# A change to a kernel

A Trainium2 kernel in Tile for eight cores. Each change is traced through the code before it is run; then its result is given, and at the end why.

## The inputs

From the reference program:

~~~python
D_MODEL = 1024
BATCH = 1
SEQ = 1024
DEPTH = 1
CHUNK = 64
Q_BLOCK = 128
MIX_WIDTH = D_MODEL
GLA_WIDTH = MIX_WIDTH // 2
DSA_WIDTH = MIX_WIDTH - GLA_WIDTH
GLA_HEADS = 4
GLA_DV = GLA_WIDTH // GLA_HEADS
GLA_DK = GLA_DV // 2
GLA_QK = GLA_HEADS * GLA_DK
GLA_LOWRANK = 16
GLA_TAU = 16.0
DSA_HEADS = 8
DSA_DH = DSA_WIDTH // DSA_HEADS
IDX_HEADS = 8
IDX_DIM = 64
TOPK_MAX = 256
D_FF = 2816
LN_EPS = 1e-5
RMS_EPS = 1e-6
DEEPNORM_ALPHA = (2.0 * DEPTH) ** 0.25
DEEPNORM_BETA = (8.0 * DEPTH) ** -0.25
IN_SPLITS = (GLA_QK, GLA_QK, GLA_WIDTH, GLA_WIDTH, GLA_LOWRANK,
             DSA_WIDTH, DSA_WIDTH, DSA_WIDTH, IDX_HEADS * IDX_DIM, IDX_DIM, IDX_HEADS)
IN_TOTAL = 2 * GLA_QK + 2 * GLA_WIDTH + GLA_LOWRANK + 3 * DSA_WIDTH + IDX_HEADS * IDX_DIM + IDX_DIM + IDX_HEADS
kernel_name = "hymba_gla_dsa_macaron_deepnorm"
_drawn_inputs = setup_float32
def setup_float32(seed: int = 0) -> dict:
    key = jax.random.key(0)
    ks = jax.random.split(key, 17)
    nrm = lambda k, shape, fan_in, gain=1.0: jax.random.normal(k, shape, jnp.float32) * (gain * fan_in ** -0.5)
    return {
        "x": jax.random.normal(ks[0], (BATCH, SEQ, D_MODEL), jnp.float32),
        "w_in": nrm(ks[1], (DEPTH, D_MODEL, IN_TOTAL), D_MODEL),
        "w_gla_a2": nrm(ks[2], (DEPTH, GLA_LOWRANK, GLA_QK), GLA_LOWRANK),
        "b_gla_a": 0.1 * jax.random.normal(ks[3], (DEPTH, GLA_QK), jnp.float32),
        "gla_norm_g": 1.0 + 0.02 * jax.random.normal(ks[4], (DEPTH, GLA_DV), jnp.float32),
        "w_out": nrm(ks[5], (DEPTH, MIX_WIDTH, D_MODEL), MIX_WIDTH, DEEPNORM_BETA),
        "ffn1_w_gu": nrm(ks[6], (DEPTH, D_MODEL, 2 * D_FF), D_MODEL),
        "ffn1_w_down": nrm(ks[7], (DEPTH, D_FF, D_MODEL), D_FF, DEEPNORM_BETA),
        "ffn2_w_gu": nrm(ks[8], (DEPTH, D_MODEL, 2 * D_FF), D_MODEL),
        "ffn2_w_down": nrm(ks[9], (DEPTH, D_FF, D_MODEL), D_FF, DEEPNORM_BETA),
        "ln1_g": 1.0 + 0.02 * jax.random.normal(ks[10], (DEPTH, D_MODEL), jnp.float32),
        "ln1_b": 0.02 * jax.random.normal(ks[11], (DEPTH, D_MODEL), jnp.float32),
        "ln2_g": 1.0 + 0.02 * jax.random.normal(ks[12], (DEPTH, D_MODEL), jnp.float32),
        "ln2_b": 0.02 * jax.random.normal(ks[13], (DEPTH, D_MODEL), jnp.float32),
        "ln3_g": 1.0 + 0.02 * jax.random.normal(ks[14], (DEPTH, D_MODEL), jnp.float32),
        "ln3_b": 0.02 * jax.random.normal(ks[15], (DEPTH, D_MODEL), jnp.float32),
    }
def setup_float32(seed=0):
    import zlib
    import numpy as np
    out = dict(_drawn_inputs(seed))
    spreads = {}
    factors = {'b_gla_a': 6.666,
     'gla_norm_g': 24.136,
     'ln2_g': 2.863,
     'ln2_b': 2.716,
     'ln3_g': 8.246,
     'ln3_b': 8.229}
    for name, (base, spread) in spreads.items():
        noise = np.random.default_rng([zlib.crc32(name.encode()), seed]).standard_normal(out[name].shape)
        drawn = base * np.exp(spread * noise) if base else spread * noise
        out[name] = __import__('jax').numpy.asarray(drawn.astype(out[name].dtype))
    for name, factor in factors.items():
        out[name] = (out[name] * factor).astype(out[name].dtype)
    return out
def setup_inputs():
    return {k: jnp.asarray(v).astype(jnp.bfloat16) for k, v in setup_float32(0).items()}
~~~

## The kernel

This version passes the check below. Parts that the changes do not touch are left out, as marked.

~~~python
import numpy as np
from concourse import mybir, bass
from concourse.libnrt import PhysicalAddress, get_dma_mask_from_physical, logical_to_physical_core_id
BF = mybir.dt.bfloat16
F16 = mybir.dt.float16
F32 = mybir.dt.float32
ALU = mybir.AluOpType
ACT = mybir.ActivationFunctionType
AX = mybir.AxisListType
ALPHA = 2.0 ** 0.25
LN_EPS = 1e-5
RMS_EPS = 1e-6
GQ, GK, GV, GG, GA = 0, 256, 512, 1024, 1536
DQ, DK, DV, IQ, IK, IW = 1552, 2064, 2576, 3088, 3600, 3664
FF = 2816
HF = FF // 2
CLAMP = 38.0
NBIS = 12
BIG = 2.0 ** 100
DEPTH = 3
SWAP_EV = (3, 5)
LAST = 0.125 / 2 ** (NBIS - 1)
def input_shard_spec():
    return {"x": (None, ("core_a", "core_b"), None)}
def target(arm, r):
    lg = arm.logical - arm.logical % 8 + r
    phys = logical_to_physical_core_id(lg, arm.node_id_4, trn_type="TRN2")
    pa = PhysicalAddress.from_phys(phys, node_id=arm.node_id_4)
    return dict(pid=pa.pnc, routing_id=pa.rid), get_dma_mask_from_physical(int(arm) % 128, phys)
def consts():
    import ml_dtypes
    bf = ml_dtypes.bfloat16
    ident = np.eye(128).astype(bf)
    tri = np.triu(np.ones((128, 128)))
    neg = np.zeros((16, 1024), np.float32)
    for c in range(16):
        neg[c, 64 * (c + 1):] = -1e20
    pref = np.zeros((8, 72), np.float32)
# ... lines 39 to 44 left out
def kernel(tc, ins, outs):
# ... lines 46 to 58 left out
    G = [list(range(8))]
    V, S, T, PL = nc.vector, nc.scalar, nc.tensor, nc.gpsimd
    pid = nc.sync.partition_id()
    h = pid % 2
    with tc.sbuf_pool(name="sb", bufs=1) as P, tc.sbuf_pool(name="wp", bufs=20) as WP, \
            tc.sbuf_pool(name="rot", bufs=2) as RP, \
            tc.manual_schedule(engines={mybir.EngineType.PE, mybir.EngineType.Activation,
                                        mybir.EngineType.DVE, mybir.EngineType.Pool}):
        pr = P.tile([128, 1024], BF, name="pr")
        ik_all = P.tile([128, 8, 128], BF, name="ik_all")
        kv_all = P.tile([128, 8, 1024], BF, name="kv_all")
        st_all = P.tile([128, 8, 130], F32, name="st_all")
        fin = P.tile([128, 8, 1024], BF, name="fin")
        PL.memset(fin[:, 1:8, :].rearrange("p a b -> p (a b)").bitcast(F32), 0.0)
        xs = P.tile([128, 2, 1024], BF, name="xs")
        nc.sync.dma_start(out=xs[:, 0, :], in_=x[0, bass.ds(h * 128, 128), :])
        ident = P.tile([128, 128], BF, name="ident")
        nc.scalar.dma_start(out=ident[:], in_=ident_d[:, :])
        lnp = P.tile([32, 128], BF, name="lnp")
        for i, nm in enumerate(["ln1_g", "ln1_b", "ln2_g", "ln2_b"]):
            nc.scalar.dma_start(out=lnp[8 * i:8 * i + 8, :], in_=ins[nm][0].rearrange("(k p) -> k p", p=128))
        chain = []
        def weight_dma(**kw):
            d = nc.sync.dma_start(**kw)
            if len(chain) >= DEPTH:
                tc.add_manual_dep(d.ins, chain[-DEPTH].ins.name,
                                  mybir.DependencyInfo(mybir.DependencyClass.Sync, mybir.DependencyReason.DATA),
                                  reason="queue depth")
            chain.append(d)
        def wtile():
            return WP.tile([128, 8, 256], BF, name="w")
        def load_cols(src, c0, n=256, dst=None, d0=0):
            t = dst if dst is not None else wtile()
            weight_dma(out=t[:, :, d0:d0 + n],
                              in_=src.rearrange("(k p) c -> p k c", p=128)[:, :, bass.ds(c0, n)])
            return t
        g1, u1 = [], []
        for j in range(5):
            g1.append(load_cols(gu1, h * HF + j * 256))
            if j == 0:
                nc.sync.dma_start(out=xs[:, 1, :], in_=x[0, bass.ds(128 - h * 128, 128), :])
# ... lines 100 to 102 left out
        last1 = t
        def load_rows(src, r0, nblk):
            t = wtile()
            v = t[:].rearrange("p k c -> p (k c)").rearrange("p (b c) -> p b c", c=1024)
            weight_dma(out=v[:, 0:nblk, :],
                              in_=src[bass.ds(r0, nblk * 128), :].rearrange("(b p) c -> p b c", p=128))
            return v
        neg = P.tile([128, 1024], BF, name="neg")
        posm = P.tile([128, 1024], BF, name="posm", tag="b3")
# ... lines 112 to 114 left out
        pref = P.tile([128, 72], F32, name="pref")
        nc.sync.dma_start(out=pref[:], in_=pref_d[bass.ds(pid, 1), :].partition_broadcast(128))
        tri = P.tile([128, 128], BF, name="tri")
        nc.sync.dma_start(out=tri[:], in_=tri_d[:, :])
        cum = P.tile([128, 128], F32, name="cum")
        nc.sync.dma_start(out=cum[:], in_=cum_d[:, :])
        a2 = P.tile([16, 256], BF, name="a2")
        nc.sync.dma_start(out=a2[:], in_=ins["w_gla_a2"][0])
        bgl = P.tile([1, 256], BF, name="bgl")
        nc.sync.dma_start(out=bgl[:], in_=ins["b_gla_a"][0:1, :])
        gng = P.tile([128, 128], BF, name="gng")
        nc.sync.dma_start(out=gng[:], in_=ins["gla_norm_g"][0:1, :].partition_broadcast(128))
        def bc_row(nm, tag, eng=nc.scalar):
            t = P.tile([128, 1024], BF, name=nm + "b", tag=tag)
            eng.dma_start(out=t[:], in_=ins[nm][0:1, :].partition_broadcast(128))
            return t
        d1 = []
        for j in range(6):
            n = 2 if j < 5 else 1
            v = load_rows(dn1, h * HF + j * 256, n)
            d1 += [v[:, i, :] for i in range(n)]
        wi = wtile()
# ... lines 137 to 139 left out
        dkw = [load_cols(w_in, DK + 256 * i) for i in range(2)]
        dvw = [load_cols(w_in, DV + 256 * i) for i in range(2)]
        dqw = [load_cols(w_in, DQ + 256 * i) for i in range(2)]
        gb1, bb1 = bc_row("ln1_g", "gb", nc.sync), bc_row("ln1_b", "bb", nc.sync)
        gqw = load_cols(w_in, GQ)
# ... lines 145 to 160 left out
        c004 = P.tile([128, 1], F32, name="c004")
        V.memset(c004[:], 0.004)
        c80 = P.tile([128, 1], F32, name="c80")
        V.memset(c80[:], 80.0)
        stepc = P.tile([128, NBIS, 2], F32, name="stepc")
# ... lines 166 to 169 left out
        ones = P.tile([1, 128], BF, name="ones")
        V.memset(ones[:], 1.0)
        epsl = P.tile([128, 1], F32, name="epsl")
        V.memset(epsl[:], LN_EPS)
        epsr = P.tile([128, 1], F32, name="epsr")
        V.memset(epsr[:], RMS_EPS)
        def bn_half(st, v, i):
            V.bn_stats(st[:, i, :], v[:, i * 512:(i + 1) * 512])
        def layer_z(st, v, nm, z):
            mv = P.tile([128, 2], F32, name="mv" + nm)
            V.bn_aggr(mv[:], st[:])
            r = P.tile([128, 1], F32, name="rstd" + nm)
            S.activation(r[:], mv[:, 1:2], ACT.Ln, bias=epsl[:])
            S.activation(r[:], r[:], ACT.Exp, scale=-0.5)
            for i in range(2):
                V.tensor_scalar(z[:, i * 512:(i + 1) * 512], v[:, i * 512:(i + 1) * 512], mv[:, 0:1], r[:],
                                op0=ALU.subtract, op1=ALU.mult)
        def to_T(PP, z, gb, dst):
            for g in range(2):
                ps = PP.tile([128, 8, 128], BF, name="tr")
                for k in range(4 * g, 4 * g + 4):
                    T.transpose(ps[:, k, :], z[:, k * 128:(k + 1) * 128], ident[:])
                for k in range(4 * g, 4 * g + 4):
                    gs, bs = gb[:, k:k + 1], gb[:, 8 + k:9 + k]
                    if not g:
                        S.activation(dst[:, k, :], ps[:, k, :], ACT.Identity, scale=gs, bias=bs)
                    else:
                        V.tensor_scalar(dst[:, k, :], ps[:, k, :], gs, bs, op0=ALU.mult, op1=ALU.add)
        cc_cm = tc.collective(replica_groups=G, shared_outs=[pr[:], ik_all[:], kv_all[:], st_all[:], fin[:]], sems=12)
        with cc_cm as cc:
            s_pr, s_ik, s_kv, s_st = cc.sems[0:4]
            s_fin = cc.sems[4:12]
            with tc.psum_pool(name="ps1", bufs=2) as PP:
                def mm():
                    return PP.tile([128, 512], F32, name="mm", bufs=6)
                xT = P.tile([128, 8, 256], BF, name="xT", tag="xT")
                for tk in range(2):
                    ps = PP.tile([128, 8, 128], BF, name="tr")
# ... lines 208 to 210 left out
                psl = PP.tile([128, 32], BF, name="psl", tag="tr")
                T.transpose(psl[:], lnp[:], ident[0:32, 0:32])
                lnT = P.tile([128, 32], F32, name="lnT")
                V.tensor_copy(lnT[:], psl[:])
                hT = P.tile([128, 11, 256], BF, name="hT", tag="hT")
                for j in range(11):
# ... lines 217 to 227 left out
                    sg = RP.tile([128, 256], BF, name="sg")
                    S.activation(sg[:], ps[:, 0:256], ACT.Silu)
                    V.tensor_tensor(hT[:, j, :], sg[:], ps[:, 256:512], op=ALU.mult)
                snd = P.tile([128, 1024], BF, name="snd", tag="b1")
                v1 = P.tile([128, 1024], F32, name="v1", tag="fA")
                bn1 = P.tile([128, 2, 6], F32, name="bn1")
                pre = P.tile([128, 1024], F32, name="pre", tag="fB")
                S.preload_act_table_set("natural_log_exp_and_others")
                for tk in (1, 0):
                    for nb in range(2):
                        sl = slice(nb * 512, (nb + 1) * 512)
                        ps = mm()
                        for k in range(11):
                            T.matmul(ps[:], hT[:, k, tk * 128:(tk + 1) * 128],
                                     d1[k][:, sl], start=(k == 0), stop=(k == 10))
                        if tk == 1:
                            S.activation(snd[:, sl], ps[:], ACT.Copy, scale=0.5)
                        else:
                            V.scalar_tensor_tensor(v1[:, sl], ps[:], 0.5, pre[:, sl], op0=ALU.mult, op1=ALU.add)
                            bn_half(bn1, v1, nb)
                    if tk == 1:
                        for arm in tc.SwitchCoreId([mybir.EngineType.Pool]):
                            r = arm.logical % 8
                            tg, m = target(arm, r ^ 1)
                            cc.remote_dma(pr[:], snd[:], remote_sem=s_pr, dma_engine_mask=m, **tg)
                            cc.wait_inc(s_pr, bin(m).count("1"), acquire=[pr[:]])
                        V.scalar_tensor_tensor(pre[:], xs[:, 0, :], ALPHA, pr[:], op0=ALU.mult, op1=ALU.add)
                z1 = P.tile([128, 1024], BF, name="z1", tag="b2")
                layer_z(bn1, v1, "1", z1)
                y1T = P.tile([128, 8, 128], BF, name="y1T", tag="yT")
                to_T(PP, z1, lnT[:, 0:16], y1T)
                def projT(ps, wt, c0, m=128, o=0):
                    for k in range(8):
                        T.matmul(ps[0:m, o:o + 128], wt[:, k, c0:c0 + m], y1T[:, k, :], start=(k == 0), stop=(k == 7))
                def projN(ps, w2):
                    for i, wt in enumerate(w2):
                        for k in range(8):
                            T.matmul(ps[:, i * 256:(i + 1) * 256], y1T[:, k, :], wt[:, k, :],
                                     start=(k == 0), stop=(k == 7))
                ikT = P.tile([128, 128], BF, name="ikT")
                ps = mm()
                projT(ps, wi, 0)
                V.tensor_copy(ikT[:], ps[:, 0:128])
                inc = cc.remote_dma_broadcast_einops(ik_all[:], ikT[:], remote_sem=s_ik, repeat="R p f -> S p R f")
                cc.wait_inc(s_ik, inc, acquire=[ik_all[:]])
                iqT = P.tile([128, 4, 128], BF, name="iqT")
                ps = mm()
                for b in range(4):
                    projT(ps, iqw[b // 2], (b % 2) * 128, 128, b * 128)
                S.activation(iqT[:].rearrange("p a b -> p (a b)"), ps[:], ACT.Copy)
                iw = P.tile([128, 8], F32, name="iw")
# ... lines 279 to 282 left out
                dg = P.tile([128, 8, 128], BF, name="dg", tag="b5")
                for hh in range(8):
                    V.tensor_scalar(dg[:, hh, :], ident[:], iw[:, hh:hh + 1], None, op0=ALU.mult)
                kv = P.tile([128, 1024], BF, name="kv")
                ps = mm()
                for b in range(4):
                    projT(ps, dkw[b // 2], (b % 2) * 128, 128, b * 128)
                V.tensor_copy(kv[:, 0:512], ps[:])
                ps = mm()
                projN(ps, dvw)
                S.activation(kv[:, 512:1024], ps[:], ACT.Copy)
                inc = cc.remote_dma_broadcast_einops(kv_all[:], kv[:], remote_sem=s_kv, repeat="R p f -> S p R f")
                cc.wait_inc(s_kv, inc, acquire=[kv_all[:]])
                ay1 = P.tile([128, 1024], BF, name="ay1")
                PL.tensor_tensor(ay1[:], z1[:], gb1[:], op=ALU.mult)
                PL.tensor_tensor(ay1[:], ay1[:], bb1[:], op=ALU.add)
                sc = [mm() for _ in range(2)]
                def score_raw(hh, nb):
                    hp = slice((hh % 2) * 64, (hh % 2) * 64 + 64)
                    ps = mm()
                    T.matmul(ps[:], iqT[hp, hh // 2, :], ik_all[hp, nb * 4:nb * 4 + 4, :], start=True, stop=True)
                    return ps
                sm = P.tile([128, 1024], F32, name="sm", tag="fA")
                junk = P.tile([128, 1024], F32, name="junk", tag="fB")
                mxx = P.tile([128, 2], F32, name="mxx")
                mnn = P.tile([128, 2], F32, name="mnn")
                scl = P.tile([128, 1], F32, name="scl")
                mid = P.tile([128, 1], F32, name="mid")
                def minmax(nb):
                    sl = slice(nb * 512, (nb + 1) * 512)
                    V.tensor_tensor_reduce(sm[:, sl], sc[nb][:], neg[:, sl], 1.0 / 0.49,
                                           mxx[:, 0:1] if nb else -3e38, op0=ALU.add, op1=ALU.max,
                                           accum_out=mxx[:, nb:nb + 1])
                    V.tensor_tensor_reduce(junk[:, sl], sc[nb][:], posm[:, sl], -1.0 / 0.49,
                                           mnn[:, 0:1] if nb else -3e38, op0=ALU.add, op1=ALU.max,
                                           accum_out=mnn[:, nb:nb + 1])
# ... lines 319 to 322 left out
                for i, (hh, nb) in enumerate(order):
# ... lines 324 to 327 left out
                    rl = RP.tile([128, 512], BF, name="rl", bufs=4)
# ... lines 329 to 337 left out
                V.reciprocal(scl[:], scl[:])
                V.scalar_tensor_tensor(mid[:], mnn[:, 1:2], scl[:], c004[:], op0=ALU.mult, op1=ALU.add)
                s16 = P.tile([128, 1024], F16, name="s16")
                S.activation(s16[:], sm[:], ACT.Relu, scale=scl[:], bias=mid[:])
                jk16 = P.tile([128, 1024], F16, name="jk16", tag="b4")
                tcur = P.tile([128, NBIS + 1], F32, name="tcur")
                tpm = P.tile([128, NBIS, 2], F32, name="tpm")
                acc = P.tile([128, NBIS], F32, name="acc")
                V.memset(tcur[:, 0:1], 0.25)
                def bisect(i):
                    V.tensor_scalar(jk16[:], s16[:], tcur[:, i:i + 1], -255.5, op0=ALU.is_ge, op1=ALU.add,
                                    accum_out=acc[:, i:i + 1])
                    V.tensor_scalar(tpm[:, i, :], stepc[:, i, :], tcur[:, i:i + 1], None, op0=ALU.add)
                    V.scalar_tensor_tensor(tcur[:, i + 1:i + 2], acc[:, i:i + 1], tpm[:, i, 0:1], tpm[:, i, 1:2],
                                           op0=ALU.min, op1=ALU.max)
                for i in range(NBIS):
                    bisect(i)
                lohi = P.tile([128, 2], F32, name="lohi")
                V.tensor_scalar(lohi[:, 0:1], tcur[:, NBIS:NBIS + 1], -LAST, 1e-4, op0=ALU.add, op1=ALU.max)
                V.tensor_scalar(lohi[:, 1:2], tcur[:, NBIS:NBIS + 1], LAST, None, op0=ALU.add)
                af = P.tile([128, NBIS], F32, name="af")
                need = P.tile([128, 1], F32, name="need")
                V.tensor_scalar(af[:], acc[:], 0.0, -2000.0, op0=ALU.is_ge, op1=ALU.mult)
                nlo = P.tile([128, 1024], BF, name="nlo", tag="b1")
                nhi = P.tile([128, 1024], BF, name="nhi", tag="b2")
# ... lines 363 to 367 left out
                sb = P.tile([128, 1024], BF, name="sb")
                V.scalar_tensor_tensor(sb[:], junk[:], need[:], nhi[:], op0=ALU.is_gt, op1=ALU.mult)
                V.tensor_tensor(sb[:], sb[:], nlo[:], op=ALU.min)
                gaT = P.tile([16, 128], BF, name="gaT")
# ... lines 372 to 374 left out
                gqk = P.tile([128, 4, 128], BF, name="gqk")
# ... lines 376 to 386 left out
                xa = P.tile([128, 256], F32, name="xa")
                ab = P.tile([128, 256], F32, name="ab")
# ... lines 389 to 392 left out
                la = P.tile([128, 256], F32, name="la")
# ... lines 394 to 396 left out
                gv = P.tile([128, 512], BF, name="gv")
# ... lines 398 to 401 left out
                bT = P.tile([128, 2, 128], F32, name="bT")
                S.activation(bT[:], psb[:, 0:256].rearrange("p (a b) -> p a b", a=2), ACT.Copy)
                stt = P.tile([128, 130], F32, name="stt")
                eq = P.tile([128, 2, 128], F32, name="eq")
                ek = P.tile([128, 2, 128], F32, name="ek")
                ekd = P.tile([128, 2, 128], BF, name="ekd")
                eqd = P.tile([128, 2, 128], BF, name="eqd")
                kd = P.tile([128, 2, 128], BF, name="kd")
                qd = P.tile([128, 2, 128], BF, name="qd")
                ke = P.tile([128, 2, 128], BF, name="ke")
                qe = P.tile([128, 2, 128], BF, name="qe")
                for p in range(2):
                    S.activation(ekd[:, p, :], bT[:, p, :], ACT.Exp, scale=-1.0, bias=bT[:, p, 127:128])
                PL.tensor_copy(stt[:, 128:130], bT[:, :, 127])
                PL.tensor_tensor(kd[:], gkT, ekd[:], op=ALU.mult)
                S.activation(eqd[:], bT[:], ACT.Exp)
                dqT = P.tile([128, 4, 128], BF, name="dqT")
                ps = mm()
                for b in range(4):
                    projT(ps, dqw[b // 2], (b % 2) * 128, 128, b * 128)
                S.activation(dqT[:].rearrange("p a b -> p (a b)"), ps[:], ACT.Copy)
                psk = PP.tile([128, 2, 128], BF, name="psk", tag="tr")
                for p in range(2):
                    T.transpose(psk[:, p, :], kd[:, p, :], ident[:])
                kdt = P.tile([128, 2, 128], BF, name="kdt")
# ... lines 427 to 435 left out
                inc = cc.remote_dma_broadcast_einops(st_all[:], stt[:], remote_sem=s_st, repeat="R p f -> S p R f")
                cc.wait_inc(s_st, inc, acquire=[st_all[:]])
                for p in range(2):
                    PL.tensor_scalar(eq[:, p, :], bT[:, p, :], bT[:, p, 63:64], CLAMP, op0=ALU.subtract, op1=ALU.min)
# ... lines 440 to 442 left out
                PL.tensor_tensor(qd[:], gqT, eqd[:], op=ALU.mult)
                PL.tensor_tensor(qe[:], gqT, eq[:], op=ALU.mult)
                PL.tensor_tensor(ke[:], gkT, ek[:], op=ALU.mult)
                ps = mm()
                projN(ps, ggw)
                gg = P.tile([128, 512], BF, name="gg")
                egg = P.tile([128, 512], F32, name="egg")
                S.activation(gg[:], ps[:], ACT.Copy)
                S.activation(egg[:], ps[:], ACT.Relu, bias=c80[:])
                S.activation(egg[:], egg[:], ACT.Exp, scale=-1.0, bias=c80[:])
                S.activation(egg[:], egg[:], ACT.Ln, bias=1.0)
                S.activation(egg[:], egg[:], ACT.Exp, scale=-1.0)
                psA = [mm() for _ in range(2)]
                for hh in range(4):
                    hp = slice((hh % 2) * 64, (hh % 2) * 64 + 64)
                    T.matmul(psA[hh % 2][:, (hh // 2) * 128:(hh // 2) * 128 + 128], ke[hp, hh // 2, :],
                             qe[hp, hh // 2, :], start=True, stop=True)
                AT = P.tile([128, 4, 128], BF, name="AT")
                for e in range(2):
                    S.activation(AT[:, 2 * e:2 * e + 2, :].rearrange("p a b -> p (a b)"), psA[e][:, 0:256], ACT.Copy)
                PL.tensor_tensor(AT[:], AT[:], tri[:].unsqueeze(1).to_broadcast([128, 4, 128]), op=ALU.mult)
                PL.tensor_tensor(egg[:], egg[:], gg[:], op=ALU.mult)
                gb2, bb2 = bc_row("ln2_g", "gb", nc.sync), bc_row("ln2_b", "bb", nc.sync)
            with tc.psum_pool(name="ps2", bufs=2, reuse_waits="tile") as PP:
                pos = []
                rs = P.tile([128, 8], F32, name="rs")
                mx8 = P.tile([128, 8], F32, name="mx8")
                sum8 = P.tile([128, 8], F32, name="sum8")
                oT = P.tile([128, 8, 128], BF, name="oT", tag="b5")
                pls, pbs, pts, trs = {}, {}, {}, {}
                def logits(hh):
                    hp = slice((hh % 2) * 64, (hh % 2) * 64 + 64)
                    bk = hh // 2
                    pl = PP.tile([128, 1024], F32, name="big")
                    for nb in range(2):
                        T.matmul(pl[:, nb * 512:(nb + 1) * 512], dqT[hp, bk, :],
                                 kv_all[hp, nb * 4:nb * 4 + 4, bk * 128:(bk + 1) * 128], start=True, stop=True)
                    pls[hh] = pl
                logits(0)
                logits(1)
                bla = P.tile([128, 2, 8], F32, name="bla")
                PL.tensor_copy(bla[:], st_all[:, :, 128:130].rearrange("p r t -> p t r"))
                Em = P.tile([128, 2, 8, 8], F32, name="Em")
                Es = P.tile([128, 2, 8], F32, name="Es")
# ... lines 487 to 494 left out
                qw = P.tile([128, 8, 2, 128], BF, name="qw", tag="xT")
                for r in range(8):
                    for p in range(2):
                        if r % 4 == 3:
                            PL.tensor_scalar(qw[:, r, p, :], qd[:, p, :], Es[:, p, r:r + 1], None, op0=ALU.mult)
                        else:
                            S.activation(qw[:, r, p, :], qd[:, p, :], ACT.Copy, scale=Es[:, p, r:r + 1])
                PL.tensor_tensor(egg[:].rearrange("p (h v) -> p h v", h=4), egg[:].rearrange("p (h v) -> p h v", h=4),
                                 gng[:].unsqueeze(1).to_broadcast([128, 4, 128]), op=ALU.mult)
                ss = P.tile([128, 4], F32, name="ss")
                og = P.tile([128, 4, 128], F32, name="og")
                oc = P.tile([128, 1024], BF, name="oc", tag="b3")
                def gla_out(e):
                    ps = PP.tile([128, 2, 128], F32, name="gl", bufs=1)
                    hp = slice(e * 64, e * 64 + 64)
                    for p in range(2):
                        T.matmul(ps[:, p, :], AT[:, 2 * e + p, :], gv[:, (2 * p + e) * 128:(2 * p + e + 1) * 128],
                                 start=True, stop=False)
                        for r in range(8):
                            T.matmul(ps[:, p, :], qw[hp, r, p, :], st_all[hp, r, p * 64:p * 64 + 64].bitcast(BF),
                                     start=False, stop=(r == 7))
                    for p in range(2):
                        S.activation(og[:, 2 * p + e, :], ps[:, p, :], ACT.Square,
                                     accum_out=ss[:, 2 * e + p:2 * e + p + 1])
                    S.activation(ss[:, 2 * e:2 * e + 2], ss[:, 2 * e:2 * e + 2], ACT.Ln, scale=1.0 / 128, bias=epsr[:])
                    S.activation(ss[:, 2 * e:2 * e + 2], ss[:, 2 * e:2 * e + 2], ACT.Exp, scale=-0.5)
                    for p in range(2):
                        S.activation(og[:, 2 * p + e, :], ps[:, p, :], ACT.Copy,
                                     scale=ss[:, 2 * e + p:2 * e + p + 1])
                    if e:
                        PL.tensor_tensor(oc[:, 0:512], og[:].rearrange("p h v -> p (h v)"), egg[:], op=ALU.mult)
                def oc_T(k0, n):
                    ps = PP.tile([128, 8, 128], BF, name="oct", tag="gl", bufs=1)
                    for k in range(n):
                        T.transpose(ps[:, k, :], oc[:, (k0 + k) * 128:(k0 + k + 1) * 128], ident[:])
                    return lambda: S.activation(oT[:, k0:k0 + n, :], ps[:, 0:n, :], ACT.Copy)
                def outproj(k):
                    for q in range(2):
                        T.matmul(pout[:, q * 512:(q + 1) * 512], oT[:, k, :], wo[k][:, q * 512:(q + 1) * 512],
                                 start=(k == 0), stop=(k == 7))
                def normalise(g):
                    V.reciprocal(rs[:, 4 * g:4 * g + 4], sum8[:, 4 * g:4 * g + 4])
                    V.tensor_tensor(oc[:, 512 + 256 * g:768 + 256 * g].rearrange("p (h d) -> p h d", h=4), pos[g][:],
                                    rs[:, 4 * g:4 * g + 4].unsqueeze(2).to_broadcast([128, 4, 64]), op=ALU.mult)
                for st in range(10):
                    if st < 8:
                        lm = P.tile([128, 1024], F32, name="lm", tag="fA" if st % 2 else "fB")
                        V.tensor_tensor_reduce(lm[:], pls[st][:], sb[:], -0.125, 3e38, op0=ALU.add, op1=ALU.min,
                                               accum_out=mx8[:, st:st + 1])
                        pb = RP.tile([128, 1024], BF, name="pb")
# ... lines 545 to 549 left out
                    if st == 7:
                        pout = PP.tile([128, 1024], F32, name="pout", tag="big")
# ... lines 552 to 554 left out
                    if 0 <= a < 8:
                        pt = PP.tile([128, 8, 128], BF, name="tr")
# ... lines 557 to 560 left out
                    if 0 <= b < 8:
                        if b % 4 == 0:
                            pos.append(PP.tile([128, 4, 64], F32, name="po", bufs=1))
                        pv = RP.tile([128, 8, 128], BF, name="pts")
# ... lines 565 to 581 left out
                    if st == 1:
                        gla_out(0)
                    if st == 2:
                        gla_out(1)
                    if st == 8:
                        outproj(3)
                        oc_T(4, 2)()
# ... lines 589 to 592 left out
                v2 = P.tile([128, 1024], F32, name="v2", tag="fA")
                bn2 = P.tile([128, 2, 6], F32, name="bn2")
# ... lines 595 to 600 left out
            with tc.psum_pool(name="ps3", bufs=2, reuse_waits="tile") as PP:
                def mm():
                    return PP.tile([128, 512], F32, name="mm3", bufs=6)
                z2 = P.tile([128, 1024], BF, name="z2", tag="b1")
                layer_z(bn2, v2, "2", z2)
                y2T = P.tile([128, 8, 128], BF, name="y2T", tag="yT")
                to_T(PP, z2, lnT[:, 16:32], y2T)
                S.preload_act_table_set("silu_and_others")
                ay2 = P.tile([128, 1024], F32, name="ay2", tag="fB")
# ... lines 610 to 612 left out
                hT2 = P.tile([128, 22, 128], BF, name="hT2", tag="hT")
                for j in range(22):
# ... lines 615 to 621 left out
                    sg = RP.tile([128, 256], BF, name="sg")
# ... lines 623 to 626 left out
                v3 = P.tile([128, 1024], F32, name="v3", tag="fA")
                bn3 = P.tile([128, 2, 6], F32, name="bn3")
# ... lines 629 to 635 left out
                z3 = P.tile([128, 1024], BF, name="z3", tag="b2")
                layer_z(bn3, v3, "3", z3)
                y3 = P.tile([128, 1024], BF, name="y3", tag="b4")
# ... lines 639 to 643 left out
                for arm in tc.SwitchCoreId([mybir.EngineType.Pool]):
# ... lines 645 to 648 left out
                    else:
                        for q in range(1, 8):
                            n = bin(target(arm, q)[1]).count("1")
                            cc.wait_inc(s_fin[q], n, acquire=[fin[:, q, :]])
        for r in range(8):
            nc.sync.dma_start(out=out[0, r * 128:(r + 1) * 128, :], in_=fin[:, r, :])
~~~

## The check

Each version is built for the chip and then run in the instruction-level simulator with its race detector on. The run must end, and the outputs must be finite and agree with the reference within bounds. A version can fail by a data race, a semaphore race, a deadlock, NaN or inf, wrong values, a read of memory that it has not written, or a refusal by the build. The simulator fills memory that was never written with NaN and refuses most reads of bytes that still belong to an earlier tile. Tile gives a tile its slot at its first write; tiles of one tag take their slots in the order in which the code first writes them, while other ready work may be reordered; a deadlock over slots is found when the kernel is built.

## Change 1, to the kernel above

~~~diff
--- before.py
+++ after.py
@@ -16,6 +16,7 @@
 HF = FF // 2
 CLAMP = 38.0
 NBIS = 12
+WARM1, WARM1B = 12, 5
 BIG = 2.0 ** 100
 DEPTH = 3
 SWAP_EV = (3, 5)
@@ -60,6 +61,7 @@
     V, S, T, PL = nc.vector, nc.scalar, nc.tensor, nc.gpsimd
     pid = nc.sync.partition_id()
     h = pid % 2
+    hpe = nc.tensor.partition_id() % 2
     with tc.sbuf_pool(name="sb", bufs=1) as P, tc.sbuf_pool(name="wp", bufs=20) as WP, \
             tc.sbuf_pool(name="rot", bufs=2) as RP, \
             tc.manual_schedule(engines={mybir.EngineType.PE, mybir.EngineType.Activation,
@@ -71,7 +73,8 @@
         fin = P.tile([128, 8, 1024], BF, name="fin")
         PL.memset(fin[:, 1:8, :].rearrange("p a b -> p (a b)").bitcast(F32), 0.0)
         xs = P.tile([128, 2, 1024], BF, name="xs")
-        nc.sync.dma_start(out=xs[:, 0, :], in_=x[0, bass.ds(h * 128, 128), :])
+        for i in range(2):
+            nc.scalar.dma_start(out=xs[:, i, :], in_=x[0, i * 128:i * 128 + 128, :])
         ident = P.tile([128, 128], BF, name="ident")
         nc.scalar.dma_start(out=ident[:], in_=ident_d[:, :])
         lnp = P.tile([32, 128], BF, name="lnp")
@@ -95,8 +98,6 @@
         g1, u1 = [], []
         for j in range(5):
             g1.append(load_cols(gu1, h * HF + j * 256))
-            if j == 0:
-                nc.sync.dma_start(out=xs[:, 1, :], in_=x[0, bass.ds(128 - h * 128, 128), :])
             u1.append(load_cols(gu1, h * HF + (FF + j * 256)))
         t = load_cols(gu1, h * HF + 1280, 128)
         load_cols(gu1, h * HF + (FF + 1280), 128, t, 128)
@@ -128,11 +129,14 @@
             t = P.tile([128, 1024], BF, name=nm + "b", tag=tag)
             eng.dma_start(out=t[:], in_=ins[nm][0:1, :].partition_broadcast(128))
             return t
+        xo = P.tile([128, 1024], BF, name="xo", tag="b4")
+        nc.sync.dma_start(out=xo[:], in_=x[0, bass.ds(h * 128, 128), :])
         d1 = []
         for j in range(6):
             n = 2 if j < 5 else 1
             v = load_rows(dn1, h * HF + j * 256, n)
             d1 += [v[:, i, :] for i in range(n)]
+        gb1, bb1 = bc_row("ln1_g", "gb", nc.sync), bc_row("ln1_b", "bb", nc.sync)
         wi = wtile()
         for src, n, d in ((IK, 64, 0), (IK, 72, 64), (GA, 16, 136)):
             load_cols(w_in, src, n, wi, d)
@@ -140,7 +144,6 @@
         dkw = [load_cols(w_in, DK + 256 * i) for i in range(2)]
         dvw = [load_cols(w_in, DV + 256 * i) for i in range(2)]
         dqw = [load_cols(w_in, DQ + 256 * i) for i in range(2)]
-        gb1, bb1 = bc_row("ln1_g", "gb", nc.sync), bc_row("ln1_b", "bb", nc.sync)
         gqw = load_cols(w_in, GQ)
         gkw = load_cols(w_in, GK)
         gvw = [load_cols(w_in, GV + 256 * i) for i in range(2)]
@@ -167,6 +170,7 @@
             st_i = 0.125 / 2 ** i
             V.memset(stepc[:, i, 0:1], st_i)
             V.memset(stepc[:, i, 1:2], -st_i)
+        wsrc = neg[:, 0:512]
         ones = P.tile([1, 128], BF, name="ones")
         V.memset(ones[:], 1.0)
         epsl = P.tile([128, 1], F32, name="epsl")
@@ -195,13 +199,18 @@
                         S.activation(dst[:, k, :], ps[:, k, :], ACT.Identity, scale=gs, bias=bs)
                     else:
                         V.tensor_scalar(dst[:, k, :], ps[:, k, :], gs, bs, op0=ALU.mult, op1=ALU.add)
-        cc_cm = tc.collective(replica_groups=G, shared_outs=[pr[:], ik_all[:], kv_all[:], st_all[:], fin[:]], sems=12)
+        cc_cm = tc.collective(replica_groups=G, shared_outs=[pr[:], ik_all[:], kv_all[:], st_all[:], fin[:]], sems=14)
         with cc_cm as cc:
-            s_pr, s_ik, s_kv, s_st = cc.sems[0:4]
+            s_ik, s_kv, s_st = cc.sems[0:3]
+            s_pr = cc.sems[12:14]
             s_fin = cc.sems[4:12]
             with tc.psum_pool(name="ps1", bufs=2) as PP:
                 def mm():
                     return PP.tile([128, 512], F32, name="mm", bufs=6)
+                def warm(n):
+                    ps = mm()
+                    for _ in range(n):
+                        T.matmul(ps[:], ident[:], wsrc, start=True, stop=True)
                 xT = P.tile([128, 8, 256], BF, name="xT", tag="xT")
                 for tk in range(2):
                     ps = PP.tile([128, 8, 128], BF, name="tr")
@@ -234,28 +243,30 @@
                 pre = P.tile([128, 1024], F32, name="pre", tag="fB")
                 S.preload_act_table_set("natural_log_exp_and_others")
                 for tk in (1, 0):
+                    off = 128 - hpe * 128 if tk else hpe * 128
                     for nb in range(2):
                         sl = slice(nb * 512, (nb + 1) * 512)
                         ps = mm()
                         for k in range(11):
-                            T.matmul(ps[:], hT[:, k, tk * 128:(tk + 1) * 128],
+                            T.matmul(ps[:], hT[:, k, bass.ds(off, 128)],
                                      d1[k][:, sl], start=(k == 0), stop=(k == 10))
                         if tk == 1:
                             S.activation(snd[:, sl], ps[:], ACT.Copy, scale=0.5)
+                            for arm in tc.SwitchCoreId([mybir.EngineType.Pool]):
+                                r = arm.logical % 8
+                                tg, m = target(arm, r ^ 1)
+                                cc.remote_dma(pr[:, sl], snd[:, sl], remote_sem=s_pr[nb], dma_engine_mask=m, **tg)
+                                cc.wait_inc(s_pr[nb], bin(m).count("1"), acquire=[pr[:, sl]])
                         else:
+                            V.scalar_tensor_tensor(pre[:, sl], xo[:, sl], ALPHA, pr[:, sl], op0=ALU.mult, op1=ALU.add)
                             V.scalar_tensor_tensor(v1[:, sl], ps[:], 0.5, pre[:, sl], op0=ALU.mult, op1=ALU.add)
                             bn_half(bn1, v1, nb)
-                    if tk == 1:
-                        for arm in tc.SwitchCoreId([mybir.EngineType.Pool]):
-                            r = arm.logical % 8
-                            tg, m = target(arm, r ^ 1)
-                            cc.remote_dma(pr[:], snd[:], remote_sem=s_pr, dma_engine_mask=m, **tg)
-                            cc.wait_inc(s_pr, bin(m).count("1"), acquire=[pr[:]])
-                        V.scalar_tensor_tensor(pre[:], xs[:, 0, :], ALPHA, pr[:], op0=ALU.mult, op1=ALU.add)
                 z1 = P.tile([128, 1024], BF, name="z1", tag="b2")
+                warm(WARM1)
                 layer_z(bn1, v1, "1", z1)
                 y1T = P.tile([128, 8, 128], BF, name="y1T", tag="yT")
                 to_T(PP, z1, lnT[:, 0:16], y1T)
+                warm(WARM1B)
                 def projT(ps, wt, c0, m=128, o=0):
                     for k in range(8):
                         T.matmul(ps[0:m, o:o + 128], wt[:, k, c0:c0 + m], y1T[:, k, :], start=(k == 0), stop=(k == 7))
@@ -270,6 +281,9 @@
                 V.tensor_copy(ikT[:], ps[:, 0:128])
                 inc = cc.remote_dma_broadcast_einops(ik_all[:], ikT[:], remote_sem=s_ik, repeat="R p f -> S p R f")
                 cc.wait_inc(s_ik, inc, acquire=[ik_all[:]])
+                ay1 = P.tile([128, 1024], BF, name="ay1")
+                PL.tensor_tensor(ay1[:], z1[:], gb1[:], op=ALU.mult)
+                PL.tensor_tensor(ay1[:], ay1[:], bb1[:], op=ALU.add)
                 iqT = P.tile([128, 4, 128], BF, name="iqT")
                 ps = mm()
                 for b in range(4):
@@ -283,19 +297,6 @@
                 dg = P.tile([128, 8, 128], BF, name="dg", tag="b5")
                 for hh in range(8):
                     V.tensor_scalar(dg[:, hh, :], ident[:], iw[:, hh:hh + 1], None, op0=ALU.mult)
-                kv = P.tile([128, 1024], BF, name="kv")
-                ps = mm()
-                for b in range(4):
-                    projT(ps, dkw[b // 2], (b % 2) * 128, 128, b * 128)
-                V.tensor_copy(kv[:, 0:512], ps[:])
-                ps = mm()
-                projN(ps, dvw)
-                S.activation(kv[:, 512:1024], ps[:], ACT.Copy)
-                inc = cc.remote_dma_broadcast_einops(kv_all[:], kv[:], remote_sem=s_kv, repeat="R p f -> S p R f")
-                cc.wait_inc(s_kv, inc, acquire=[kv_all[:]])
-                ay1 = P.tile([128, 1024], BF, name="ay1")
-                PL.tensor_tensor(ay1[:], z1[:], gb1[:], op=ALU.mult)
-                PL.tensor_tensor(ay1[:], ay1[:], bb1[:], op=ALU.add)
                 sc = [mm() for _ in range(2)]
                 def score_raw(hh, nb):
                     hp = slice((hh % 2) * 64, (hh % 2) * 64 + 64)
@@ -338,7 +339,9 @@
                 V.reciprocal(scl[:], scl[:])
                 V.scalar_tensor_tensor(mid[:], mnn[:, 1:2], scl[:], c004[:], op0=ALU.mult, op1=ALU.add)
                 s16 = P.tile([128, 1024], F16, name="s16")
-                S.activation(s16[:], sm[:], ACT.Relu, scale=scl[:], bias=mid[:])
+                S.activation(s16[:, 0:512], sm[:, 0:512], ACT.Relu, scale=scl[:], bias=mid[:])
+                V.tensor_scalar(sm[:, 512:1024], sm[:, 512:1024], scl[:], mid[:], op0=ALU.mult, op1=ALU.add)
+                V.tensor_scalar(s16[:, 512:1024], sm[:, 512:1024], 0.0, None, op0=ALU.max)
                 jk16 = P.tile([128, 1024], F16, name="jk16", tag="b4")
                 tcur = P.tile([128, NBIS + 1], F32, name="tcur")
                 tpm = P.tile([128, NBIS, 2], F32, name="tpm")
@@ -415,11 +418,6 @@
                 PL.tensor_copy(stt[:, 128:130], bT[:, :, 127])
                 PL.tensor_tensor(kd[:], gkT, ekd[:], op=ALU.mult)
                 S.activation(eqd[:], bT[:], ACT.Exp)
-                dqT = P.tile([128, 4, 128], BF, name="dqT")
-                ps = mm()
-                for b in range(4):
-                    projT(ps, dqw[b // 2], (b % 2) * 128, 128, b * 128)
-                S.activation(dqT[:].rearrange("p a b -> p (a b)"), ps[:], ACT.Copy)
                 psk = PP.tile([128, 2, 128], BF, name="psk", tag="tr")
                 for p in range(2):
                     T.transpose(psk[:, p, :], kd[:, p, :], ident[:])
@@ -443,6 +441,49 @@
                 PL.tensor_tensor(qd[:], gqT, eqd[:], op=ALU.mult)
                 PL.tensor_tensor(qe[:], gqT, eq[:], op=ALU.mult)
                 PL.tensor_tensor(ke[:], gkT, ek[:], op=ALU.mult)
+                psA = [mm() for _ in range(2)]
+                for hh in range(4):
+                    hp = slice((hh % 2) * 64, (hh % 2) * 64 + 64)
+                    T.matmul(psA[hh % 2][:, (hh // 2) * 128:(hh // 2) * 128 + 128], ke[hp, hh // 2, :],
+                             qe[hp, hh // 2, :], start=True, stop=True)
+                AT = P.tile([128, 4, 128], BF, name="AT")
+                for e in range(2):
+                    S.activation(AT[:, 2 * e:2 * e + 2, :].rearrange("p a b -> p (a b)"), psA[e][:, 0:256], ACT.Copy)
+                kv = P.tile([128, 1024], BF, name="kv")
+                ps = mm()
+                for b in range(4):
+                    projT(ps, dkw[b // 2], (b % 2) * 128, 128, b * 128)
+                V.tensor_copy(kv[:, 0:512], ps[:])
+                ps = mm()
+                projN(ps, dvw)
+                S.activation(kv[:, 512:1024], ps[:], ACT.Copy)
+                inc = cc.remote_dma_broadcast_einops(kv_all[:], kv[:], remote_sem=s_kv, repeat="R p f -> S p R f")
+                cc.wait_inc(s_kv, inc, acquire=[kv_all[:]])
+                PL.tensor_tensor(AT[:], AT[:], tri[:].unsqueeze(1).to_broadcast([128, 4, 128]), op=ALU.mult)
+                bla = P.tile([128, 2, 8], F32, name="bla")
+                PL.tensor_copy(bla[:], st_all[:, :, 128:130].rearrange("p r t -> p t r"))
+                Em = P.tile([128, 2, 8, 8], F32, name="Em")
+                Es = P.tile([128, 2, 8], F32, name="Es")
+                for p in range(2):
+                    PL.tensor_tensor(Em[:, p], bla[:, p].unsqueeze(1).to_broadcast([128, 8, 8]),
+                                     pref[:, 0:64].rearrange("p (a b) -> p a b", a=8), op=ALU.mult)
+                for w in (4, 2, 1):
+                    PL.tensor_tensor(Em[:, :, :, 0:w], Em[:, :, :, 0:w], Em[:, :, :, w:2 * w], op=ALU.add)
+                S.activation(Es[:], Em[:, :, :, 0], ACT.Exp)
+                for p in range(2):
+                    PL.tensor_tensor(Es[:, p, :], Es[:, p, :], pref[:, 64:72], op=ALU.mult)
+                qw = P.tile([128, 8, 2, 128], BF, name="qw", tag="xT")
+                for r in range(8):
+                    for p in range(2):
+                        if r % 4 == 3:
+                            PL.tensor_scalar(qw[:, r, p, :], qd[:, p, :], Es[:, p, r:r + 1], None, op0=ALU.mult)
+                        else:
+                            S.activation(qw[:, r, p, :], qd[:, p, :], ACT.Copy, scale=Es[:, p, r:r + 1])
+                dqT = P.tile([128, 4, 128], BF, name="dqT")
+                ps = mm()
+                for b in range(4):
+                    projT(ps, dqw[b // 2], (b % 2) * 128, 128, b * 128)
+                S.activation(dqT[:].rearrange("p a b -> p (a b)"), ps[:], ACT.Copy)
                 ps = mm()
                 projN(ps, ggw)
                 gg = P.tile([128, 512], BF, name="gg")
@@ -452,16 +493,33 @@
                 S.activation(egg[:], egg[:], ACT.Exp, scale=-1.0, bias=c80[:])
                 S.activation(egg[:], egg[:], ACT.Ln, bias=1.0)
                 S.activation(egg[:], egg[:], ACT.Exp, scale=-1.0)
-                psA = [mm() for _ in range(2)]
-                for hh in range(4):
-                    hp = slice((hh % 2) * 64, (hh % 2) * 64 + 64)
-                    T.matmul(psA[hh % 2][:, (hh // 2) * 128:(hh // 2) * 128 + 128], ke[hp, hh // 2, :],
-                             qe[hp, hh // 2, :], start=True, stop=True)
-                AT = P.tile([128, 4, 128], BF, name="AT")
+                PL.tensor_tensor(egg[:], egg[:], gg[:], op=ALU.mult)
+                PL.tensor_tensor(egg[:].rearrange("p (h v) -> p h v", h=4), egg[:].rearrange("p (h v) -> p h v", h=4),
+                                 gng[:].unsqueeze(1).to_broadcast([128, 4, 128]), op=ALU.mult)
+                ss = P.tile([128, 4], F32, name="ss")
+                og = P.tile([128, 4, 128], F32, name="og")
+                oc = P.tile([128, 1024], BF, name="oc", tag="b3")
+                pso = [mm() for _ in range(2)]
                 for e in range(2):
-                    S.activation(AT[:, 2 * e:2 * e + 2, :].rearrange("p a b -> p (a b)"), psA[e][:, 0:256], ACT.Copy)
-                PL.tensor_tensor(AT[:], AT[:], tri[:].unsqueeze(1).to_broadcast([128, 4, 128]), op=ALU.mult)
-                PL.tensor_tensor(egg[:], egg[:], gg[:], op=ALU.mult)
+                    hp = slice(e * 64, e * 64 + 64)
+                    for p in range(2):
+                        po = pso[e][:, p * 128:(p + 1) * 128]
+                        T.matmul(po, AT[:, 2 * e + p, :], gv[:, (2 * p + e) * 128:(2 * p + e + 1) * 128],
+                                 start=True, stop=False)
+                        for r in range(8):
+                            T.matmul(po, qw[hp, r, p, :], st_all[hp, r, p * 64:p * 64 + 64].bitcast(BF),
+                                     start=False, stop=(r == 7))
+                for e in range(2):
+                    for p in range(2):
+                        S.activation(og[:, 2 * p + e, :], pso[e][:, p * 128:(p + 1) * 128], ACT.Square,
+                                     accum_out=ss[:, 2 * e + p:2 * e + p + 1])
+                S.activation(ss[:], ss[:], ACT.Ln, scale=1.0 / 128, bias=epsr[:])
+                S.activation(ss[:], ss[:], ACT.Exp, scale=-0.5)
+                for e in range(2):
+                    for p in range(2):
+                        S.activation(og[:, 2 * p + e, :], pso[e][:, p * 128:(p + 1) * 128], ACT.Copy,
+                                     scale=ss[:, 2 * e + p:2 * e + p + 1])
+                PL.tensor_tensor(oc[:, 0:512], og[:].rearrange("p h v -> p (h v)"), egg[:], op=ALU.mult)
                 gb2, bb2 = bc_row("ln2_g", "gb", nc.sync), bc_row("ln2_b", "bb", nc.sync)
             with tc.psum_pool(name="ps2", bufs=2, reuse_waits="tile") as PP:
                 pos = []
@@ -480,49 +538,6 @@
                     pls[hh] = pl
                 logits(0)
                 logits(1)
-                bla = P.tile([128, 2, 8], F32, name="bla")
-                PL.tensor_copy(bla[:], st_all[:, :, 128:130].rearrange("p r t -> p t r"))
-                Em = P.tile([128, 2, 8, 8], F32, name="Em")
-                Es = P.tile([128, 2, 8], F32, name="Es")
-                for p in range(2):
-                    PL.tensor_tensor(Em[:, p], bla[:, p].unsqueeze(1).to_broadcast([128, 8, 8]),
-                                     pref[:, 0:64].rearrange("p (a b) -> p a b", a=8), op=ALU.mult)
-                for w in (4, 2, 1):
-                    PL.tensor_tensor(Em[:, :, :, 0:w], Em[:, :, :, 0:w], Em[:, :, :, w:2 * w], op=ALU.add)
-                S.activation(Es[:], Em[:, :, :, 0], ACT.Exp)
-                for p in range(2):
-                    PL.tensor_tensor(Es[:, p, :], Es[:, p, :], pref[:, 64:72], op=ALU.mult)
-                qw = P.tile([128, 8, 2, 128], BF, name="qw", tag="xT")
-                for r in range(8):
-                    for p in range(2):
-                        if r % 4 == 3:
-                            PL.tensor_scalar(qw[:, r, p, :], qd[:, p, :], Es[:, p, r:r + 1], None, op0=ALU.mult)
-                        else:
-                            S.activation(qw[:, r, p, :], qd[:, p, :], ACT.Copy, scale=Es[:, p, r:r + 1])
-                PL.tensor_tensor(egg[:].rearrange("p (h v) -> p h v", h=4), egg[:].rearrange("p (h v) -> p h v", h=4),
-                                 gng[:].unsqueeze(1).to_broadcast([128, 4, 128]), op=ALU.mult)
-                ss = P.tile([128, 4], F32, name="ss")
-                og = P.tile([128, 4, 128], F32, name="og")
-                oc = P.tile([128, 1024], BF, name="oc", tag="b3")
-                def gla_out(e):
-                    ps = PP.tile([128, 2, 128], F32, name="gl", bufs=1)
-                    hp = slice(e * 64, e * 64 + 64)
-                    for p in range(2):
-                        T.matmul(ps[:, p, :], AT[:, 2 * e + p, :], gv[:, (2 * p + e) * 128:(2 * p + e + 1) * 128],
-                                 start=True, stop=False)
-                        for r in range(8):
-                            T.matmul(ps[:, p, :], qw[hp, r, p, :], st_all[hp, r, p * 64:p * 64 + 64].bitcast(BF),
-                                     start=False, stop=(r == 7))
-                    for p in range(2):
-                        S.activation(og[:, 2 * p + e, :], ps[:, p, :], ACT.Square,
-                                     accum_out=ss[:, 2 * e + p:2 * e + p + 1])
-                    S.activation(ss[:, 2 * e:2 * e + 2], ss[:, 2 * e:2 * e + 2], ACT.Ln, scale=1.0 / 128, bias=epsr[:])
-                    S.activation(ss[:, 2 * e:2 * e + 2], ss[:, 2 * e:2 * e + 2], ACT.Exp, scale=-0.5)
-                    for p in range(2):
-                        S.activation(og[:, 2 * p + e, :], ps[:, p, :], ACT.Copy,
-                                     scale=ss[:, 2 * e + p:2 * e + p + 1])
-                    if e:
-                        PL.tensor_tensor(oc[:, 0:512], og[:].rearrange("p h v -> p (h v)"), egg[:], op=ALU.mult)
                 def oc_T(k0, n):
                     ps = PP.tile([128, 8, 128], BF, name="oct", tag="gl", bufs=1)
                     for k in range(n):
@@ -579,10 +594,6 @@
                             pass
                     if st == 6:
                         normalise(0)
-                    if st == 1:
-                        gla_out(0)
-                    if st == 2:
-                        gla_out(1)
                     if st == 8:
                         outproj(3)
                         oc_T(4, 2)()
~~~

### Trace

1. The hunks in order.
 - `WARM1, WARM1B = 12, 5` adds constants, and `hpe` adds a PE value, the parity of the core.
 - `xs` is loaded in fixed row order from the scalar queue; the two sync loads of `xs` go.
 - `xo` is a new tile of tag `b4`, 2048 bytes per partition. The `gb1`/`bb1` loads move up.
 - `wsrc = neg[:, 0:512]`; `sems=14`; `s_pr` becomes two semaphores, 12 and 13; `warm(n)` writes one `mm` tile.
 - The FFN1 down loop takes `hT` at a register offset, exchanges `pr` by halves, and builds `pre` from `xo`.
 - `ay1` moves up, to before `iqT`. The `kv` projection and its broadcast move after `psA`/`AT`.
 - `s16` is computed by ScalarE in half 0 and by VectorE in half 1.
 - `Em`, `Es`, `qw` and the GLA output move into `ps1`, with `pso` from tag `mm`; `dqT` moves later within `ps1`. `gla_out` goes, and tag `gl` keeps only `oct`.

2. Token order. Formerly `xs[:, 0, :]` was the core's own half. Now columns 0–127 of `hT` are rows 0–127 on both cores. Can the core send the wrong half?
 - Core with parity 0: tk=1 gives `off = 128 - 0 = 128`, the partner's rows; tk=0 gives 0, its own rows.
 - Core with parity 1: tk=1 gives 0; tk=0 gives 128. Both offsets plus 128 stay within 256.
 - The residual reads `xo`, loaded from `bass.ds(h * 128, 128)`, so own rows meet own rows. The values agree.

3. Is the register offset legal as a stationary operand? `hT[:, k, bass.ds(off, 128)]` moves only the free dimension; partitions stay 0–127. Offsets 0 and 128 of bf16 are element aligned. `hpe` comes from `nc.tensor.partition_id()`, so the value belongs to the engine that uses it. The Trainium skill's SBUF page wants aligned starts and partitions from dim 0 only, and both hold. Whether the builder takes a register there does not show in the printed lines; a small risk remains.

4. The `pr` exchange. For nb=0 the Pool queue holds: send `snd[:, 0:512]` with `s_pr[0]`, wait `s_pr[0]`; then nb=1: send `snd[:, 512:1024]` with `s_pr[1]`, wait `s_pr[1]`.
 - Can two in-flight transfers fill one count? No. Each half has its own semaphore, which is what the Trainium skill's DMA page asks for per in-flight slot. The wait amount is the popcount of the same mask.
 - `s_fin = cc.sems[4:12]` ends at 11, `s_pr` takes 12 and 13, and `cc.sems[0:3]` takes 0 to 2. Index 3 is unused, and nothing waits on it.
 - Mutual wait? Each core sends half 0 before waiting for half 0. Half 1 follows on both in the same order. No cycle.
 - `snd[:, 512:1024]` may be written by ScalarE while half 0 is sent: disjoint bytes.
 - `pre[:, sl]` reads `pr[:, sl]` after `acquire=[pr[:, sl]]` of the same slice. Closed.

5. `xo` and tag `b4`. The order of first writes is `xo` (sync DMA), `jk16` (VectorE), `y3`. `jk16` waits for the two `pre` instructions, which precede it on VectorE. Both earlier tiles are 2048 bytes, so there is no growth. The DMA needs no slot from anyone. Closed.

6. `warm`. Who writes `neg[:, 0:512]` before PE reads it? The load is among lines left out. `minmax` reads all of `neg` in both halves, so it is filled whole, and the tile dependency orders PE after its writer. Values are 0 or -1e20, and `ident` makes each product one such value plus zeros: finite in fp32. Twelve, then five, matmuls write one bank with `start=True`; nobody reads. TensorE matmuls complete in program order. The tile is released after the last write. For slots, the tiles before it are evacuated by ScalarE and VectorE operations that precede it in code; six slots suffice.

7. `ay1`. It reads `z1` (tag `b2`) and `gb1`/`bb1`, now on Pool after the `ik` wait. `nhi` later takes `b2` and waits for `ay1`. Pool at that point has waited only for `ik`, sent by each core before its own wait. `gb2` takes tag `gb` after `ay1` as before. Closed.

8. `s16`. VectorE computes `sm * scl + mid` in place on columns 512–1023, then `max` 0 into F16. ScalarE computes `Relu` on 0–511. The byte ranges are disjoint. In place with identical addresses does not shift one half onto the other.
 - A masked entry is about -2e20 times `scl`, a negative number, hence 0 as with Relu.
 - Does a later line read `sm` and now get scaled values in one half? The next printed user of `fA` is `lm`. Lines 363–367 are left out and are not judged; the thresholds in `lohi` are on the scale of `s16`.
 - Rounding differs by one fp32 step before F16: negligible.

9. The moved chain: can the in-order queues form a cycle?
 - PE: `psA`, `dkw`, `dvw`, `dqw`, `ggw`, `pso`.
 - ScalarE: two AT copies, kv copy, `Es`, twelve `qw` copies, `dqT`, `gg`/`egg`, `og`.
 - VectorE: `kv[:, 0:512]`.
 - Pool: `st` send and wait, `eq`…`ke`, `kv` send and wait, AT mask, `bla`, `Em`, the `Es` multiply, four `qw`, `egg`, `oc`.
 - `psA` needs `ke`, behind the `st` wait; `stt` is produced without `psA`. `kv` send needs PE and ScalarE operations that come before `Es`. `Es` needs `Em`, behind the `kv` wait, which needs only every core's earlier send. The `qw` copies need the Pool multiply already issued. `pso` needs `qw`, and nothing `qw` needs comes after `pso`. Acyclic.

10. `mm` slots in that stretch: psA0, psA1, kv, kv, dqT, ggw, pso0, pso1. pso0 reuses a slot released by an AT copy, long before. At most six are live. `psA` after `qe` reuses slots whose readers precede it. No slot cycle.

11. Banks. `pso[e]` is one bank. Group p=0 is nine matmuls ending with `stop`; group p=1 then starts and clears bits, but p=0 is complete and its data stay, as the Trainium skill's PSUM page states. ScalarE reads only after both. Rows 0–63 and rows 64–127 go to separate banks, `pso[0]` and `pso[1]`, so different row tiles of 64 do not share one. `ps1` remains 6 + 2 banks; `ps2` is 4 + 2 + 1 + 1.

12. GLA data and tags. Columns `2 * e + p` of `ss` are all written by four Square accumulators before the joint Ln and Exp. `og[:, 2 * p + e]` keeps head order. `egg` receives `gg`, then `gng`, before `oc`. `qw` takes `xT` after FFN1; `oc` takes `b3` after `posm` is read by `minmax`. Pool touches no PSUM: `AT`, `bT`, `egg`, `og` are SBUF.

13. Weights. The load order of `wtile` is unchanged, while `dkw`, `dvw`, `dqw` are consumed later. They are about loads 21 to 26, so no load before 41 waits for them. `gqw`, `gkw`, `gvw`, `ggw` fall near 27 to 32 and wait on FFN1 weights. No inversion; `y1T` stays until `ggw`, before `y2T`.

14. Weighing. No fault was found. The riskiest new access is the register-offset `hT` operand, closed by `off = 128 - hpe * 128 if tk else hpe * 128` together with the `xo` load; next is the split `pr`, closed by `cc.wait_inc(s_pr[nb], ..., acquire=[pr[:, sl]])`. Remaining doubt lies in the builder's acceptance and the left-out lines. The forecast is a pass.

Verdict before the run: it passes the check (chance of passing: 80 in 100).

### Result

The version passed the check.

## Why change 1 passed

A near version deadlocked:

~~~text
concourse.bass_interp.DeadlockException: Deadlock detected!
Tile ln2_gb_3285 (needed by I-3286, InstDMACopy from kernel.py::130) is waiting for a slot of tag 'gb' of pool 'sb' (bufs=1); all of that tag's slots are held by ln1_gb_198.
Tile ln2_bb_3287 (needed by I-3288, InstDMACopy from kernel.py::130) is waiting for a slot of tag 'bb' of pool 'sb' (bufs=1); all of that tag's slots are held by ln1_bb_200.
Tile nhi_2948 (needed by I-2950, InstTensorScalarPtr from kernel.py::364) is waiting for a slot of tag 'b2' of pool 'sb' (bufs=1); all of that tag's slots are held by z1_2687.
[cut]
~~~

From that version to this one:

~~~diff
--- before.py
+++ after.py
@@ -137,4 +137,5 @@
             v = load_rows(dn1, h * HF + j * 256, n)
             d1 += [v[:, i, :] for i in range(n)]
+        gb1, bb1 = bc_row("ln1_g", "gb", nc.sync), bc_row("ln1_b", "bb", nc.sync)
         wi = wtile()
         for src, n, d in ((IK, 64, 0), (IK, 72, 64), (GA, 16, 136)):
@@ -144,5 +145,4 @@
         dvw = [load_cols(w_in, DV + 256 * i) for i in range(2)]
         dqw = [load_cols(w_in, DQ + 256 * i) for i in range(2)]
-        gb1, bb1 = bc_row("ln1_g", "gb", nc.sync), bc_row("ln1_b", "bb", nc.sync)
         gqw = load_cols(w_in, GQ)
         gkw = load_cols(w_in, GK)
@@ -282,4 +282,7 @@
                 inc = cc.remote_dma_broadcast_einops(ik_all[:], ikT[:], remote_sem=s_ik, repeat="R p f -> S p R f")
                 cc.wait_inc(s_ik, inc, acquire=[ik_all[:]])
+                ay1 = P.tile([128, 1024], BF, name="ay1")
+                PL.tensor_tensor(ay1[:], z1[:], gb1[:], op=ALU.mult)
+                PL.tensor_tensor(ay1[:], ay1[:], bb1[:], op=ALU.add)
                 iqT = P.tile([128, 4, 128], BF, name="iqT")
                 ps = mm()
@@ -518,7 +521,4 @@
                                      scale=ss[:, 2 * e + p:2 * e + p + 1])
                 PL.tensor_tensor(oc[:, 0:512], og[:].rearrange("p h v -> p (h v)"), egg[:], op=ALU.mult)
-                ay1 = P.tile([128, 1024], BF, name="ay1")
-                PL.tensor_tensor(ay1[:], z1[:], gb1[:], op=ALU.mult)
-                PL.tensor_tensor(ay1[:], ay1[:], bb1[:], op=ALU.add)
                 gb2, bb2 = bc_row("ln2_g", "gb", nc.sync), bc_row("ln2_b", "bb", nc.sync)
             with tc.psum_pool(name="ps2", bufs=2, reuse_waits="tile") as PP:
~~~

The easiest place to break was `z1`'s slot. `nhi` carries tag `b2`, as `z1` does, and with `bufs=1` it cannot be written until the last reader of `z1` has run. That reader includes Pool's `PL.tensor_tensor(ay1[:], z1[:], gb1[:], op=ALU.mult)`.

The passing version issues this multiply after the `ikT` broadcast and before the scores. What Pool then needs is `z1`, `gb1` and the work ahead of it, none of which needs `nhi`.

The near version issued it after `oc`. The first four Pool instructions after the late `kv` send included the AT mask and `Em`; `Em` feeds `Es`, `qw`, `pso` and finally `oc`. The `kv` send needs `V.tensor_copy(kv[:, 0:512], ps[:])`, which VectorE issues after `V.scalar_tensor_tensor(sb[:], junk[:], need[:], nhi[:], ...)`. So `nhi` waited for `ay1`, `ay1` for Pool's earlier work, and that work for VectorE behind `nhi`. The message names `nhi` held by `z1`. The `gb` and `bb` lines follow: `gb2` and `bb2` need slots that `ay1` has not released.

The rule is the message's slot rule, with the written order in which `tc.manual_schedule` keeps the VectorE and Pool instructions. The message is cut, so the middle of the cycle is likely, read from the code. In the kernel before the change, `kv` and `ay1` both preceded `nhi`.

On a chip. No chip run of this version is shown, and a pass in the simulator leaves that open.

The trace in hindsight. The forecast was right. Step 7 decided it with "`nhi` later takes `b2` and waits for `ay1`", and it did look at what stands before `ay1` on Pool, but it named only a wait for `ik`, which Pool does not run, and did not ask whether any of that work needs `nhi`. Step 9's cycle search lists for VectorE only `kv[:, 0:512]`, omitting the earlier `nhi` consumer `sb`, so the near version's cycle was outside it. Step 14 ranked the `hT` offset as riskiest; the `ay1` order was.

False: step 4, "the Pool queue holds: send ... wait"; step 7, "Pool at that point has waited only for `ik`"; step 9, "behind the `st` wait" and "behind the `kv` wait" as Pool waits. `cc.wait_inc` holds no engine by default; later accesses to the acquired buffers wait. `ke` reads no acquired buffer, and `Em` is held through `bla`, which reads `st_all`, so by the `st` count and not the `kv` count. Step 9's "`kv` send needs PE and ScalarE operations" also leaves out the VectorE copy into `kv[:, 0:512]`, the link that closes the near version's cycle.

The pass settles step 3's builder doubt. Steps 6 and 8 rested partly on left-out lines.

To carry over. When a projection and its send are moved later on in-order queues, check for each single-slot tag that neither the old tile's last reader nor the work ahead of it on its queue waits for work that needs the tag's next tile or stands behind it.
